# A change to a kernel

A Trainium2 kernel in raw Bass for eight cores. Each change is traced through the code before it is run; then its result is given, and at the end why.

## The inputs

From the reference program:

~~~python
D_MODEL = 1024
BATCH = 8
SEQ = 4096
DEPTH = 2
MEM_LEN = 256
BLOCK = 128
DIFF_HEADS = 8
DIFF_DK = 64
DIFF_DV = 2 * DIFF_DK
SWA_HEADS = 8
SWA_KV_HEADS = 2
SWA_HD = 64
WINDOW = 128
MEM_HEADS = 4
MEM_HD = 128
N_BRANCH = 3
D_FF = 2816
NEG_INF = -1e30
EPS = 1e-6
DIFF_QK_W = DIFF_HEADS * 2 * DIFF_DK
DIFF_V_W = DIFF_HEADS * DIFF_DV
SWA_Q_W = SWA_HEADS * SWA_HD
SWA_KV_W = SWA_KV_HEADS * SWA_HD
MEM_Q_W = MEM_HEADS * MEM_HD
GATE_W = N_BRANCH * D_MODEL
IN_SIZES = [DIFF_QK_W, DIFF_QK_W, DIFF_V_W, SWA_Q_W, SWA_KV_W, SWA_KV_W, MEM_Q_W, GATE_W]
IN_SPLITS = [int(v) for v in np.cumsum(IN_SIZES)[:-1]]
IN_W = int(sum(IN_SIZES))
kernel_name = "hybrid_gated_diffattn_swa_mem_macaron"
def setup_inputs(seed: int = 0) -> dict:
    key = jax.random.key(seed)
    ks = jax.random.split(key, 24)
    L, D, F = DEPTH, D_MODEL, D_FF
    def w(k, shape, fan_in):
        return jax.random.normal(k, shape, jnp.float32) * (fan_in ** -0.5)
    def gain(k, shape):
        return 1.0 + 0.01 * jax.random.normal(k, shape, jnp.float32)
    return {
        "x": jax.random.normal(ks[0], (BATCH, SEQ, D), jnp.float32),
        "mem": jax.random.normal(ks[1], (BATCH, MEM_LEN, D), jnp.float32),
        "ffn1_norm": gain(ks[2], (L, D)),
        "ffn1_wi": w(ks[3], (L, D, 2 * F), D),
        "ffn1_wo": w(ks[4], (L, F, D), F),
        "mix_norm": gain(ks[5], (L, D)),
        "w_in": w(ks[6], (L, D, IN_W), D),
        "diff_lambda": 0.1 * jax.random.normal(ks[7], (L, 4, DIFF_DK), jnp.float32),
        "diff_subnorm": gain(ks[8], (L, DIFF_DV)),
        "swa_sinks": 0.5 * jax.random.normal(ks[9], (L, SWA_HEADS), jnp.float32),
        "mem_norm": gain(ks[10], (L, D)),
        "w_mem_kv": w(ks[11], (L, D, 2 * MEM_Q_W), D),
        "w_br_diff": w(ks[12], (L, DIFF_V_W, D), DIFF_V_W),
        "w_br_swa": w(ks[13], (L, SWA_Q_W, D), SWA_Q_W),
        "w_br_mem": w(ks[14], (L, MEM_Q_W, D), MEM_Q_W),
        "w_out": w(ks[15], (L, D, D), D),
        "ffn2_norm": gain(ks[16], (L, D)),
        "ffn2_wi": w(ks[17], (L, D, 2 * F), D),
        "ffn2_wo": w(ks[18], (L, F, D), F),
        "final_norm": gain(ks[19], (D,)),
    }
~~~

## The kernel

This version passes the check below. Parts that the changes do not touch are left out, as marked.

~~~python
import math
import numpy as np
from contextlib import ExitStack
import concourse.bass as bass
import concourse.mybir as mybir
from concourse.bass_utils import run_bass_kernel_spmd
F32 = mybir.dt.float32
BF16 = mybir.dt.bfloat16
ALU = mybir.AluOpType
AF = mybir.ActivationFunctionType
D = 1024
S = 4096
# ... lines 13 to 18 left out
T = 512
NT = S // T
KC = D // 128
NJ = DFF // 128
NJP = NJ // 2
NEG = -30000.0
# ... lines 25 to 29 left out
TOT = 196608
VS = 130
OR = 129
# ... lines 33 to 35 left out
class Res:
    __slots__ = ("name", "writers", "readers", "base", "dead")
    def __init__(self, name="", base=()):
        self.name = name
        self.writers = []
        self.readers = []
        self.base = list(base)
        self.dead = False
# ... lines 44 to 52 left out
class Rec:
    def __init__(self, nc, stack):
        self.nc = nc
        self.ops = {e: [] for e in ENGS}
        self.esem = {e: stack.enter_context(nc.semaphore("s_" + e)) for e in ENGS if e != "sp"}
# ... lines 58 to 64 left out
    def op(self, eng, fn, reads=(), writes=(), dma=False, over=()):
# ... lines 66 to 112 left out
    def plan(self):
        seen = {e: {} for e in ENGS}
        esem = set(id(s) for s in self.esem.values())
        for o in self.seq:
# ... lines 117 to 124 left out
            for k, (sem, val, d) in want.items():
                if any(x is not d and x.snap.get(k, 0) >= val for _, _, x in want.values()):
                    continue
                o.waits.append((sem, val))
# ... lines 129 to 137 left out
    def emit(self):
# ... lines 139 to 150 left out
        with nc.Block() as block:
            def run(ename):
                def body(eng):
                    for o in self.ops[ename]:
# ... lines 155 to 158 left out
                        ins = o.fn(eng)
                        if o.dma:
                            ins.then_inc(o.tok[0], 16)
                        elif o.needed:
                            ins.then_inc(o.tok[0], 1)
# ... lines 164 to 172 left out
        self.res = res
        self.lo = lo
# ... lines 175 to 177 left out
class Mem:
# ... lines 179 to 183 left out
    def span(self, off, size, mir=None):
        mir = self.mir if mir is None else mir
        lo = TOT - off - size if mir else off
# ... lines 187 to 190 left out
    def alloc(self, off, size, name, mir=None):
        lo, hi = self.span(off, size, mir)
# ... lines 193 to 209 left out
        res = Res(name, base)
# ... lines 211 to 214 left out
    def free(self, *bufs):
        for b in bufs:
            for e in self.live:
                if e[2] is b.res:
                    e[3] = True
        for f in self.on_free:
            f()
class Loader:
    def __init__(self, mem):
        self.mem = mem
        self.q = []
    def add(self, off, size, fn, mir=None, ready=None):
        lo, hi = self.mem.span(off, size, mir)
        self.q.append((lo, hi, fn, ready))
    def pump(self):
        while self.q:
            lo, hi, fn, ready = self.q[0]
# ... lines 232 to 237 left out
def mm_group(ps, pairs, start=True, stop=True, skip=False):
    def fn(e):
        ins = None
        n = len(pairs)
        for i, (l, r) in enumerate(pairs):
            ins = e.matmul(ps, lhsT=l, rhs=r, start=(start and i == 0), stop=(stop and i == n - 1),
                           skip_group_check=skip)
        return ins
    return fn
# ... lines 247 to 252 left out
def _build(nc, stack):
    rec = Rec(nc, stack)
    g = Ctx()
    g.nc, g.rec = nc, rec
    def din(name, shape, dt=F32):
        return nc.dram_tensor(name, list(shape), dt, kind="ExternalInput").ap()
    def scr(name, shape, dt):
        return nc.dram_tensor(name, list(shape), dt, kind="Internal").ap()
# ... lines 261 to 296 left out
    def sb(name, shape, dt):
        return stack.enter_context(nc.sbuf_tensor(name, list(shape), dt))
    g.BIG = sb("BIG", [128, TOT // 2], BF16)
    g.mem = Mem(g.BIG)
    g.wl = Loader(g.mem)
    g.al = Loader(g.mem)
    g.mem.on_free = [g.wl.pump, g.al.pump]
    g.PS = stack.enter_context(nc.psum_tensor("PS", [128, 4096], F32))
    g.psum = [g.PS[:, i * 512:(i + 1) * 512] for i in range(8)]
    g.psr = [Res("ps%d" % i) for i in range(8)]
    g.W = {}
    g.rc = Res("const")
# ... lines 309 to 315 left out
    g.nhalf = g.small[:, 60:64]
    rec.op("dve", lambda e: e.memset(g.nhalf, -0.5), writes=[g.rc])
    g.qpat = sb("qpat_sb", [128, T], BF16)
# ... lines 319 to 344 left out
    rec = g.rec
# ... lines 346 to 362 left out
        mem = g.mem
# ... lines 364 to 377 left out
        g, rec = self.g, self.g.rec
# ... lines 379 to 391 left out
def prologue(g):
    rec, mem, sm = g.rec, g.mem, g.small
    mem.mir = False
# ... lines 395 to 443 left out
    for l in range(DEPTH):
# ... lines 445 to 447 left out
        for a in range(2):
# ... lines 449 to 454 left out
            rec.op("dve", lambda e, x=x, b=b, c=c, km=km: e.scalar_tensor_tensor(out=x.ap, in0=b.f32,
                                                                                 scalar=sm[:, c:c + 1], in1=km.f32,
                                                                                 op0=ALU.mult, op1=ALU.mult),
                   reads=[b.res, r_st, km.res], writes=[x.res])
            rec.op("sp", lambda e, x=x, l=l, a=a: e.dma_start(out=g.MN[l, a * 128:(a + 1) * 128, :], in_=x.ap),
                   reads=[x.res], writes=[g.r_MN[l]], dma=True)
        mem.free(km)
def load_T(g, buf, src, t, r_src, nw, c0=0, nc8=8, n=T):
    assert len(r_src.writers) == nw, (r_src.name, t, len(r_src.writers), nw)
    out = buf.ap[:, c0 * n:(c0 + nc8) * n].rearrange("p (c n) -> p c n", c=nc8)
    g.rec.op("sp", lambda e: e.dma_start(out=out, in_=src, transpose=True) if t is None else
             e.dma_start(out=out, in_=src[t * T:(t + 1) * T, :], transpose=True),
             reads=[r_src], writes=[buf.res], dma=True)
def request_ffn(g, l, which, mir):
    rec, mem = g.rec, g.mem
# ... lines 470 to 472 left out
    for jp in range(NJP):
        off = OFF_FFN["wi"] + 8192 * jp
        def fn(jp=jp, off=off):
            b = mem.alloc(off, 8192, "wi", mir)
            g.W[("wi", key, jp)] = b
            v = b.ap.rearrange("p (c a n) -> p c a n", c=KC, a=2)
# ... lines 479 to 502 left out
def precast_ops(g, l, which):
    rec = g.rec
# ... lines 505 to 507 left out
    for jp in range(NJP):
        g.r_W16[("wi", key, jp)] = Res("W16")
        for a in range(2):
            def fn(jp=jp, a=a):
                dst = g.WI16[key][jp].rearrange("p (c a n) -> p c a n", c=KC, a=2)[:, :, a, :]
                c0 = a * DFF + jp * 256
                rec.op("pool", lambda e: e.dma_start(out=dst, in_=wi_d[:, :, c0:c0 + 256]),
                       writes=[g.r_W16[("wi", key, jp)]], dma=True)
            out.append(fn)
    for jp in range(NJP):
        g.r_W16[("wo", key, jp)] = Res("W16")
# ... lines 519 to 522 left out
        out.append(fn)
    return out
def ffn(g, l, which):
    rec, mem = g.rec, g.mem
# ... lines 527 to 530 left out
    mem.mir = mir
# ... lines 532 to 545 left out
    for t in range(NT):
# ... lines 547 to 551 left out
        for j in range(NJ):
            jp, jj = j // 2, j % 2
            wb = g.W[("wi", key, jp)]
            for part in range(2):
                pi = part * 2 + j % 2
                prs = []
                for c in range(KC):
                    o0 = c * 512 + part * 256 + jj * 128
                    prs.append((wb.ap[:, o0:o0 + 128], xb.ap[:, c * T:(c + 1) * T]))
                rec.op("pe", mm_group(g.psum[pi], prs), reads=[wb.res, xb.res], writes=[g.psr[pi]])
            sj, hj = sa[j % 2], hidb[j]
            rec.op("act", lambda e, j=j, sj=sj: e.activation(out=sj.f32, in_=g.psum[j % 2], func=AF.Silu),
                   reads=[g.psr[j % 2]], writes=[sj.res])
            rec.op("dve", lambda e, j=j, sj=sj, hj=hj: e.tensor_tensor(out=hj.ap, in0=sj.f32, in1=g.psum[2 + j % 2],
                                                                       op=ALU.mult),
# ... lines 567 to 569 left out
            if t == NT - 1 and jj == 1:
                mem.free(wb)
        if t >= NT - 2:
            mem.free(xb)
# ... lines 574 to 585 left out
        for s in range(4):
            b = rb[s]
            for n in range(2):
                pi = 4 + (2 * s + n) % 4
                for j0, j1 in ([(j, j + 1) for j in range(NJ)] if s == 0 and n == 0 else [(0, NJ)]):
                    prs, rd = [], []
                    for j in range(j0, j1):
                        wb = g.W[("wo", key, j // 2)]
                        o0 = (j % 2) * D + n * 512
                        prs.append((hidb[j].ap[:, s * 128:(s + 1) * 128], wb.ap[:, o0:o0 + 512]))
                        rd += [hidb[j].res, wb.res]
                    rec.op("pe", mm_group(g.psum[pi], prs, start=(j0 == 0), stop=(j1 == NJ)), reads=rd,
                           writes=[g.psr[pi]])
                ro = b.f32[:, n * 512:(n + 1) * 512]
                rec.op("dve", lambda e, ro=ro, pi=pi: e.scalar_tensor_tensor(out=ro, in0=g.psum[pi], scalar=0.5, in1=ro,
                                                                             op0=ALU.mult, op1=ALU.add),
# ... lines 602 to 604 left out
            if s + 2 < 4:
                rb.append(ld(s + 2))
# ... lines 607 to 609 left out
            else:
                rec.op("sp", lambda e, r0=r0, b=b: e.dma_start(out=g.R[r0:r0 + 128, :], in_=b.f32), reads=[b.res],
# ... lines 612 to 614 left out
        if t == NT - 1:
            mem.free(*[g.W[("wo", key, jp)] for jp in range(NJP)])
    mem.free(*(hidb + sa + rows.bufs()))
    g.rows = None
def final_rows(g, rows, b, kg, r0):
    rec = g.rec
    last = rows_norm(g, b.f32, b.res, rows, 0, kg, b.f32, b.res)
    def fin():
        last()
        g.rec.outs.append(rec.op("sp", lambda e: e.dma_start(out=g.out[r0:r0 + 128, :], in_=b.f32), reads=[b.res],
# ... lines 625 to 639 left out
def request_mix(g, l):
    rec, mem = g.rec, g.mem
# ... lines 642 to 645 left out
    def wsm():
        b = mem.alloc(O_WSM, KC * SM_W * 2, "wsm", mir)
        g.W[("wsm", l)] = b
        v = b.ap.rearrange("p (c n) -> p c n", c=KC)
# ... lines 650 to 652 left out
    def wkd():
        b = mem.alloc(O_WKD, KC * 256 * 2, "wkd", mir)
        g.W[("wkd", l)] = b
        v = b.ap.rearrange("p (c n) -> p c n", c=KC)
        for kv in range(2):
            for half in range(2):
                o = kv * 128 + half * 64
# ... lines 660 to 667 left out
    g.wl.add(O_WSM, KC * SM_W * 2, wsm, mir)
    g.wl.add(O_WKD, KC * 256 * 2, wkd, mir)
# ... lines 670 to 681 left out
    for t in range(1, NT):
        g.al.add(O_UT + 8192 * (7 - t), 8192, lambda t=t: ut(t), mir,
                 ready=(lambda: len(g.r_XN[NT - 1].writers) == 4 and g.rows is None) if t == 7 else None)
    def wd(h):
        b = mem.alloc(6144 * (7 - h), 6144, "wdiff", mir)
        g.W[("wd", l, h)] = b
        v = b.ap.rearrange("p (a c n) -> p a c n", a=3, c=KC)
        for a in range(3):
            c0 = a * 1024 + h * 128
            rec.op("pool", lambda e, a=a, c0=c0: e.dma_start(out=v[:, a, :, :], in_=wv[:, :, c0:c0 + 128]),
                   writes=[b.res], dma=True)
    for h in range(8):
        g.wl.add(6144 * (7 - h), 6144, lambda h=h: wd(h), mir)
def swa_mem(g, l):
    rec, mem, sm = g.rec, g.mem, g.small
    mir = l == 1
    mem.mir = mir
# ... lines 699 to 719 left out
    mv3 = mv.ap.rearrange("p (b n) -> p b n", n=VS)
# ... lines 721 to 728 left out
    def proj(t):
# ... lines 730 to 733 left out
        def q(cs):
            pi = pjbank()
            ps = g.psum[pi]
            rec.op("pe", mm_group(ps, [(Wsm(c, 3072 + cs * 128), U(c)) for c in range(KC)]),
                   reads=[wsm.res, g.uT[t].res], writes=[g.psr[pi]])
            o = cs * 1024
            rec.op("dve", lambda e: e.tensor_scalar(out=QZ[b].ap[0:64, o:o + T], in0=ps[0:64, :], scalar1=0.125,
                                                    scalar2=None, op0=ALU.mult), reads=[g.psr[pi]], writes=[QZ[b].res])
            rec.op("act", lambda e: e.mul(out=QZ[b].ap[64:128, o + T:o + 2 * T], in_=ps[64:128, :], mul=0.125),
                   reads=[g.psr[pi]], writes=[QZ[b].res])
        def k(kv):
            pi = pjbank()
            ps = g.psum[pi]
            rec.op("pe", mm_group(ps, [(wkd.ap[:, c * 256 + kv * 128:c * 256 + (kv + 1) * 128], U(c)) for c in range(KC)]),
                   reads=[wkd.res, g.uT[t].res], writes=[g.psr[pi]])
            kd = KD[t % 3]
            rec.op("dve", lambda e: e.tensor_copy(out=kd.ap[:, kv * T:(kv + 1) * T], in_=ps), reads=[g.psr[pi]],
                   writes=[kd.res])
        def v():
            pi = pjbank()
            ps = g.psum[pi]
            ub = g.uT[t].ap
            def mm(e):
                ins = None
                for blk in range(4):
                    for c in range(KC):
                        o = c * T + blk * 128
                        ins = e.matmul(ps[:, blk * 128:(blk + 1) * 128], lhsT=ub[:, o:o + 128], rhs=Wsm(c, 3712),
                                       start=(c == 0), stop=(c == KC - 1))
                return ins
            rec.op("pe", mm, reads=[wsm.res, g.uT[t].res], writes=[g.psr[pi]])
            vd = V1[t % 3].ap.rearrange("p (b n) -> p b n", n=V1W)[:, :, 0:64]
            rec.op("dve", lambda e: e.tensor_copy(out=vd, in_=ps.rearrange("p (b n) -> p b n", n=64)),
                   reads=[g.psr[pi]], writes=[V1[t % 3].res])
        def m(hm):
            pi = pjbank()
            ps = g.psum[pi]
            rec.op("pe", mm_group(ps, [(Wsm(c, 3840 + hm * 128), U(c)) for c in range(KC)]),
                   reads=[wsm.res, g.uT[t].res], writes=[g.psr[pi]])
            rec.op("act", lambda e: e.copy(out=QM[b].ap[:, hm * T:(hm + 1) * T], in_=ps), reads=[g.psr[pi]],
                   writes=[QM[b].res])
        for kv in range(2):
            out.append(lambda kv=kv: k(kv))
        out.append(v)
        for cs in range(4):
            out.append(lambda cs=cs: q(cs))
        for hm in range(4):
            out.append(lambda hm=hm: m(hm))
# ... lines 782 to 788 left out
    for hm in range(4):
        pi = pjbank()
        ps = g.psum[pi]
        rec.op("pe", mm_group(ps[:, 0:MEM], [(WM(c, hm * 128, 128), memT.ap[:, c * MEM:(c + 1) * MEM]) for c in range(KC)]),
               reads=[wm[0].res, wm[1].res, memT.res], writes=[g.psr[pi]])
        rec.op("dve", lambda e, hm=hm, ps=ps: e.tensor_copy(out=mk.ap[:, hm * MEM:(hm + 1) * MEM], in_=ps[:, 0:MEM]),
               reads=[g.psr[pi]], writes=[mk.res])
    for mc in range(2):
        pi = pjbank()
        ps = g.psum[pi]
        rec.op("pe", mm_group(ps, [(memT.ap[:, c * MEM + mc * 128:c * MEM + (mc + 1) * 128], WM(c, 512, 512))
                                   for c in range(KC)]),
               reads=[wm[0].res, wm[1].res, memT.res], writes=[g.psr[pi]])
        rec.op("dve", lambda e, mc=mc, ps=ps: e.tensor_copy(out=mv3[:, 4 * mc:4 * mc + 4, 0:128],
                                                            in_=ps.rearrange("p (b n) -> p b n", n=128)),
               reads=[g.psr[pi]], writes=[mv.res])
    mem.free(wm[0], wm[1], memT)
# ... lines 806 to 808 left out
    dens = [(sm[:, 32 + 4 * i:36 + 4 * i], Res("den")) for i in range(2)]
    denm = [(sm[:, 8 + 2 * i:10 + 2 * i], Res("denm")) for i in range(2)]
# ... lines 811 to 817 left out
    def emit_qk(it, i, t):
        b = t % 2
        sb_i = i % 2
        Sb = g.psum[sb_i]
        p = P[i % 4]
        if it[0] == "s":
            _, qb, cs = it
            kv = cs // 2
            n = 4 * t + qb
            ws = (1,) if n == 0 else (0, 1)
            def qk(e):
                ins = None
                first = True
                for hh in range(2):
                    for w in ws:
                        o = cs * 1024 + hh * T + qb * 128
                        ins = e.matmul(Sb[:, hh * 256 + w * 128:hh * 256 + (w + 1) * 128], lhsT=kblk(kv, n - 1 + w),
                                       rhs=QZ[b].ap[:, o:o + 128], start=first, stop=False, skip_group_check=True)
                        first = False
                mb = C_SWAMB + 2 * cs * 256
                if n == 0:
                    for hh in range(2):
                        ins = e.matmul(Sb[:, hh * 256 + 128:hh * 256 + 256], lhsT=g.identb,
                                       rhs=g.cb[:, mb + hh * 256 + 128:mb + hh * 256 + 256], start=False, stop=(hh == 1),
                                       skip_group_check=True)
                else:
                    ins = e.matmul(Sb, lhsT=g.identb, rhs=g.cb[:, mb:mb + 512], start=False, stop=True,
                                   skip_group_check=True)
                return ins
            rd = [QZ[b].res, KD[(n // 4) % 3].res, g.rc]
            if n > 0:
                rd.append(KD[((n - 1) // 4) % 3].res)
# ... lines 850 to 857 left out
        else:
            _, hm, mc = it
            rec.op("pe", mm_group(Sb, [(mk.ap[:, hm * MEM + mc * 128:hm * MEM + (mc + 1) * 128],
# ... lines 861 to 865 left out
    def emit_pv(it, i, t):
        p = P[i % 4]
        if it[0] == "s":
            _, qb, cs = it
            kv = cs // 2
            n = 4 * t + qb
# ... lines 872 to 875 left out
            def pv(e):
                ins = None
                for hh in range(2):
                    r = (cs % 2) * 2 + hh
                    for w in ws:
                        ins = e.matmul(g.psum[bk][:, r * 65:(r + 1) * 65],
                                       lhsT=p.ap[:, hh * 256 + w * 128:hh * 256 + (w + 1) * 128],
                                       rhs=vblk(kv, n - 1 + w), start=(r == 0 and w == ws[0]), stop=(w == 1),
                                       skip_group_check=True)
                return ins
            rd = [p.res, V1[(n // 4) % 3].res]
            if n > 0:
                rd.append(V1[((n - 1) // 4) % 3].res)
            rec.op("pe", pv, reads=rd, writes=[g.psr[bk]])
            if cs % 2 == 1:
# ... lines 891 to 893 left out
                o3 = g.psum[bk][:, 0:260].rearrange("p (h n) -> p h n", n=65)
# ... lines 895 to 897 left out
                o = qb * 512 + h0 * 64
                rec.op("dve", lambda e: e.tensor_tensor(
                    out=osb.ap[:, o:o + 256].rearrange("p (h n) -> p h n", n=64), in0=o3[:, :, 0:64],
                    in1=den[:, 0:4].unsqueeze(2).to_broadcast([128, 4, 64]), op=ALU.mult),
                    reads=[g.psr[bk], r_den], writes=[osb.res])
        else:
# ... lines 904 to 906 left out
            for half in range(2):
                bk = 2 + (nob[0] - 1 + half) % 4
                def pvm(e, half=half, bk=bk):
                    ins = None
                    for q2 in range(2):
                        qb = half * 2 + q2
                        ins = e.matmul(g.psum[bk][:, q2 * OR:(q2 + 1) * OR], lhsT=p.ap[:, qb * 128:(qb + 1) * 128],
                                       rhs=mv.ap[:, (mc * 4 + hm) * VS:(mc * 4 + hm) * VS + OR],
                                       start=(mc == 0 and q2 == 0), stop=(mc == 1), skip_group_check=True)
                    return ins
                rec.op("pe", pvm, reads=[p.res, mv.res], writes=[g.psr[bk]])
                if mc == 1:
                    den, r_den = denm[nden[1] % 2]
                    nden[1] += 1
                    o3 = g.psum[bk][:, 0:2 * OR].rearrange("p (h n) -> p h n", n=OR)
                    rec.op("dve", lambda e, o3=o3, den=den: e.reciprocal(out=den, in_=o3[:, :, 128]), reads=[g.psr[bk]],
                           writes=[r_den])
                    ov = omb.ap.rearrange("p (q n) -> p q n", q=4)[:, half * 2:half * 2 + 2, hm * 128:(hm + 1) * 128]
                    rec.op("dve", lambda e, o3=o3, ov=ov, den=den: e.tensor_tensor(
                        out=ov, in0=o3[:, :, 0:128], in1=den.unsqueeze(2).to_broadcast([128, 2, 128]),
                        op=ALU.mult), reads=[g.psr[bk], r_den], writes=[omb.res])
    for t in range(NT):
        items = [("s", qb, cs) for qb in range(4) for cs in range(4)] + [("m", hm, mc) for hm in range(4) for mc in range(2)]
        fill = proj(t + 1) if t + 1 < NT else []
        nf = len(fill)
        if t == NT - 1:
            mem.free(wsm, wkd)
            att_begin(g, l)
        for i, it in enumerate(items):
            emit_qk(it, nit[0] + i, t)
            while fill and (nf - len(fill)) * 22 <= i * nf:
                fill.pop(0)()
# ... lines 939 to 943 left out
        rec.op("sp", lambda e, r0=r0: e.dma_start(out=g.OS[r0:r0 + T, :].rearrange("(q p) n -> p q n", p=128),
                                                  in_=osb.ap.rearrange("p (q n) -> p q n", q=4)),
               reads=[osb.res], writes=[g.r_OS[t]], dma=True)
        rec.op("sp", lambda e, r0=r0: e.dma_start(out=g.OM[r0:r0 + T, :].rearrange("(q p) n -> p q n", p=128),
                                                  in_=omb.ap.rearrange("p (q n) -> p q n", q=4)),
               reads=[omb.res], writes=[g.r_OM[t]], dma=True)
    mem.free(*(P + KD + V1 + QZ + QM + [mk, mv, osb, omb]))
O_KA = 114688
O_VH = 147456
O_QA = 164096
# ... lines 954 to 961 left out
def ka_init(g, l, kb):
    rec, mem = g.rec, g.mem
    out = []
    for m in range(2):
        b = mem.alloc(O_KA + 16384 * kb + 8192 * m, 8192, "KA")
        lo = 64 * (1 - m)
        rec.op("pool", lambda e, b=b, lo=lo: e.memset(b.ap[lo:lo + 64, :], 0.0), writes=[b.res])
        rec.op("pool", lambda e, b=b, lo=lo: e.dma_start(out=b.ap[lo:lo + 3, :], in_=g.kpat_d[:, :]), writes=[b.res],
               dma=True, over=[b.res])
        out.append(b)
    return out
def att_begin(g, l):
    g.KA = [ka_init(g, l, 0), None]
def diff_attention(g, l):
    rec, mem, sm = g.rec, g.mem, g.small
    mir = l == 1
    mem.mir = mir
    li = 0.8 - 0.6 * math.exp(-0.3 * l)
    g.KA[1] = ka_init(g, l, 1)
    KA = g.KA
    KAr = [[Res("KA", [(w, True) for m in range(2) for w in KA[kb][m].res.writers]) for t in range(NT)] for kb in range(2)]
    Vh = [mem.alloc(O_VH + 8320 * b, 8320, "Vh") for b in range(2)]
    for b in range(2):
        v3 = Vh[b].ap.rearrange("p (k n) -> p k n", n=VS)
        rec.op("pool", lambda e, v3=v3: e.memset(v3[:, :, 128:VS], 1.0), writes=[Vh[b].res])
    Vr = [[Res("Vh", [(w, True) for w in Vh[b].res.writers]) for t in range(NT)] for b in range(2)]
    NQ = 3
    QA = [[mem.alloc(O_QA + 2048 * b + 1024 * m, 1024, "QA") for m in range(2)] for b in range(NQ)]
    for b in range(NQ):
        for m in range(2):
            lo = 64 * (1 - m)
            rec.op("dve", lambda e, b=b, m=m, lo=lo: e.memset(QA[b][m].ap[lo:lo + 64, :], 0.0), writes=[QA[b][m].res])
    Pd = [mem.alloc(O_PD + 2048 * b, 2048, "Pd") for b in range(NPD)]
    Osb = [mem.alloc(O_OSB + 4128 * b, 4128, "Osb") for b in range(2)]
    Ab = mem.alloc(O_A, 4096, "A")
    t0 = mem.alloc(O_T0, 2048, "t0")
    on = [mem.alloc(O_ON + 1024 * b, 1024, "on") for b in range(2)]
    rsb = [mem.alloc(O_RS + 128 * b, 128, "rs") for b in range(2)]
    rec.op("sp", lambda e: e.dma_start(out=g.dgain[:], in_=g.dsub_d[l].partition_broadcast(128)),
           writes=[g.r_dgain], dma=True)
    rec.op("dve", lambda e: e.tensor_scalar(out=g.dgain[:], in0=g.dgain[:], scalar1=1.0 - li, scalar2=None, op0=ALU.mult),
# ... lines 1003 to 1008 stand in the diff
    def O(r):
        o = (4 + r // 3) * 512 + (r % 3) * OR
        return g.PS[:, o:o + OR]
    def wd(h, a, c):
        o = a * 1024 + c * 128
        return g.W[("wd", l, h)].ap[:, o:o + 128]
    def pieces(h, t, pis=(PJ, PJ, PJ)):
        kb = h % 2
        qb = (h * NT + t) % NQ
# ... lines 1018 to 1073 stand in the diff
        for qt in range(NT):
            for kb in range(4 * (qt + 1)):
# ... lines 1076 to 1091 stand in the diff
            f()
    pre = precast_ops(g, l, 1) + (precast_ops(g, l + 1, 0) if l + 1 < DEPTH else [])
    npre = len(pre)
    request_merge(g, l)
    request_ffn(g, l, 1, not mir)
    pending = []
    def pv(h, qt, kb, pb):
        hb = h % 2
        j0 = max(kb - 4 * qt, 0)
        for bk in range(3):
            rs_ = [r for r in range(3 * bk, min(3 * bk + 3, 8)) if r // 2 >= j0]
            if not rs_:
                continue
            def mm(e, rs_=rs_):
                ins = None
                for r in rs_:
                    j, m = r // 2, r % 2
                    ins = e.matmul(O(r), lhsT=Pd[pb].ap[:, m * T + j * 128:m * T + (j + 1) * 128],
                                   rhs=Vh[hb].ap[:, kb * VS:kb * VS + OR], start=(kb == 0 and r % 3 == 0),
                                   stop=(kb == 4 * qt + j), skip_group_check=True)
                return ins
            rec.op("pe", mm, reads=[Pd[pb].res, Vr[hb][kb // 4]], writes=[g.psr[4 + bk]])
        dl = kb - 4 * qt
        if dl >= 1:
            evict(dl - 1, nep[0] % 2)
        if dl == 3:
            epilogue(h, qt)
    def evict(bk, eb):
        n = 3 if bk < 2 else 2
        rec.op("dve", lambda e: e.tensor_copy(out=Osb[eb].f32[:, bk * 3 * OR:(bk * 3 + n) * OR],
                                              in_=g.psum[4 + bk][:, 0:n * OR]),
               reads=[g.psr[4 + bk]], writes=[Osb[eb].res])
    nep = [0]
    def epilogue(h, qt):
# ... lines 1126 to 1133 left out
        def e1():
            rec.op("dve", lambda e: e.reciprocal(out=r8[:, 0:8], in_=O3[:, :, 128]), reads=[Osb[eb].res], writes=[r_rs])
            rec.op("dve", lambda e: e.tensor_scalar(out=rl[:, :, 1], in0=rl[:, :, 1], scalar1=lam, scalar2=None,
                                                    op0=ALU.mult), reads=[r_rs, g.r_sm], writes=[r_rs])
            rec.op("dve", lambda e: e.tensor_tensor(out=A3, in0=O3[:, :, 0:128],
                                                    in1=r8[:, 0:8].unsqueeze(2).to_broadcast([128, 8, 128]), op=ALU.mult),
                   reads=[Osb[eb].res, r_rs], writes=[Ab.res])
        def e2():
            rec.op("dve", lambda e: e.tensor_tensor(out=t03, in0=A4[:, :, 0, :], in1=A4[:, :, 1, :], op=ALU.add),
                   reads=[Ab.res], writes=[t0.res])
            rec.op("pool", lambda e: e.tensor_tensor(out=Ab.f32[:, 0:512], in0=t0.f32, in1=t0.f32, op=ALU.mult),
                   reads=[t0.res], writes=[Ab.res])
        def e3():
            rec.op("dve", lambda e: e.reduce_sum(out=r8[:, 8:12], in_=A3[:, 0:4, :], axis=mybir.AxisListType.X),
                   reads=[Ab.res], writes=[r_rs])
            rec.op("pool", lambda e: e.tensor_scalar(out=r8[:, 8:12], in0=r8[:, 8:12], scalar1=1.0 / 128, scalar2=EPS,
                                                     op0=ALU.mult, op1=ALU.add), reads=[r_rs], writes=[r_rs])
            rec.op("pool", lambda e: e.tensor_tensor(out=r8[:, 12:16], in0=r8[:, 8:12], in1=g.nhalf, op=ALU.pow),
                   reads=[r_rs, g.rc], writes=[r_rs])
        def e4(js):
            for j in js:
                rec.op("dve", lambda e, j=j: e.scalar_tensor_tensor(
                    out=on[eb].ap[:, j * 128:(j + 1) * 128], in0=t0.f32[:, j * 128:(j + 1) * 128],
                    scalar=r8[:, 12 + j:13 + j], in1=g.dgain[:], op0=ALU.mult, op1=ALU.mult),
                    reads=[t0.res, r_rs, g.r_dgain], writes=[on[eb].res])
            if js[-1] == 3:
                r0 = qt * T
                rec.op("sp", lambda e: e.dma_start(
                    out=g.OD[r0:r0 + T, h * 128:(h + 1) * 128].rearrange("(j p) n -> p j n", p=128),
                    in_=on[eb].ap.rearrange("p (j n) -> p j n", j=4)), reads=[on[eb].res], writes=[g.r_OD[qt]], dma=True)
        pending.append((nst[0] + 1, e1))
        pending.append((nst[0] + 2, e2))
        pending.append((nst[0] + 4, e3))
        pending.append((nst[0] + 6, lambda: e4((0, 1))))
        pending.append((nst[0] + 7, lambda: e4((2, 3))))
    nst = [0]
    queue = []
    for i, (h, qt, kb) in enumerate(steps):
# ... lines 1172 to 1177 stand in the diff
        qb = (h * NT + qt) % NQ
        dl = kb - 4 * qt
        c0 = 128 * dl if dl > 0 else 0
        def qk(e):
            ins = None
            for m in range(2):
                Sb = Sslot[sl][:, m * T:(m + 1) * T]
                ins = e.matmul(Sb[:, c0:T], lhsT=KA[hb][m].ap[:, kb * 128:(kb + 1) * 128], rhs=QA[qb][m].ap[:, c0:T],
                               start=True, stop=(dl < 0), skip_group_check=True)
                if dl >= 0:
                    ins = e.matmul(Sb[:, c0:c0 + 128], lhsT=g.identb, rhs=g.tri, start=False, stop=True,
                                   skip_group_check=True)
            return ins
        rec.op("pe", mk_qk(KA, QA, Sslot, g, hb, sl, qb, kb, dl, c0),
               reads=[KAr[hb][kb // 4], QA[qb][0].res, QA[qb][1].res, g.rc], writes=r_S[sl])
        bias = 2.0 ** (-(h + 1)) * 128.0 * dl
        rec.op("act", lambda e, pb=pb, c0=c0, bias=bias, sl=sl: e.activation(
            out=Pd[pb].ap.rearrange("p (m n) -> p m n", m=2)[:, :, c0:T],
            in_=Sslot[sl].rearrange("p (m n) -> p m n", m=2)[:, :, c0:T], func=AF.Exp, bias=bias),
# ... lines 1197 to 1204 stand in the diff
        if len(queue) > LAG:
            pv(*queue.pop(0))
    while queue:
        nst[0] += 1
        pv(*queue.pop(0))
    while pending:
        pending.pop(0)[1]()
    for b in KA[0] + KA[1]:
        pass
    for kb in range(2):
        for m in range(2):
            for t in range(NT):
                KA[kb][m].res.readers += KAr[kb][t].readers
                KA[kb][m].res.writers += KAr[kb][t].writers
    for b in range(2):
        for t in range(NT):
            Vh[b].res.readers += Vr[b][t].readers
            Vh[b].res.writers += Vr[b][t].writers
    mem.free(*(KA[0] + KA[1] + Vh + [q for qq in QA for q in qq] + Pd + Osb + [Ab, t0] + on + rsb))
def mk_qk(KA, QA, Sslot, g, hb, sl, qb, kb, dl, c0):
    def qk(e):
        ins = None
        for m in range(2):
            Sb = Sslot[sl][:, m * T:(m + 1) * T]
            ins = e.matmul(Sb[:, c0:T], lhsT=KA[hb][m].ap[:, kb * 128:(kb + 1) * 128], rhs=QA[qb][m].ap[:, c0:T],
                           start=True, stop=(dl < 0), skip_group_check=True)
            if dl >= 0:
                ins = e.matmul(Sb[:, c0:c0 + 128], lhsT=g.identb, rhs=g.tri, start=False, stop=True,
                               skip_group_check=True)
        return ins
    return qk
O_BR = (81920, 86016, 73728, 77824, 65536, 69632, 106496, 110592)
O_M2WO = 90112
O_U = (49152, 114688)
O_ODT = (57344, 122880)
O_OSMT = (188416, 131072)
O_MG = 139264
O_SG = 147456
O_M = 159744
OFF_M2 = {"rt": (165888, 169984, 174080, 184320), "junk": 178176, "xr": (180224, 182272)}
def request_merge(g, l):
    rec, mem = g.rec, g.mem
    mir = l == 1
    wv = g.w_in[l].rearrange("(c p) n -> p c n", p=128)
    def wg(oc):
        b = mem.alloc(6144 * (7 - oc), 6144, "wg", mir)
        g.W[("wg", l, oc)] = b
        v = b.ap.rearrange("p (a c n) -> p a c n", a=3, c=KC)
# ... lines 1253 to 1290 left out
    g.al.add(O_ODT[0], 8192, od0, mir, ready=lambda: len(g.r_OD[0].writers) == 8 and not g.r_OD[0].readers)
    g.al.add(O_U[0], 8192, u0, mir)
def merge(g, l):
    rec, mem = g.rec, g.mem
    mir = l == 1
    mem.mir = mir
# ... lines 1297 to 1301 left out
    def lo(b, t):
        load_T(g, mos[b], g.OS, t, g.r_OS[t], 1, 0, 4)
        load_T(g, mos[b], g.OM, t, g.r_OM[t], 1, 4, 4)
    lo(0, 0)
# ... lines 1306 to 1314 left out
    def gates(t, oc):
# ... lines 1316 to 1318 left out
        for br in range(3):
            s = sg[nsg[0] % 6]
            nsg[0] += 1
            out.append(s)
            rec.op("pe", mm_group(g.psum[br], [(w.ap[:, br * 1024 + c * 128:br * 1024 + (c + 1) * 128],
                                                mu[b].ap[:, c * T:(c + 1) * T]) for c in range(KC)]),
                   reads=[w.res, mu[b].res], writes=[g.psr[br]])
            rec.op("act", lambda e, br=br, s=s: e.activation(out=s.f32, in_=g.psum[br], func=AF.Sigmoid),
                   reads=[g.psr[br]], writes=[s.res])
        return out
    def branches(t, oc, sgs):
        b = t % 2
        w = g.W[("br", l, oc)]
        for br, k0, nk, src, o in ((0, 0, 8, mod[b], 0), (1, 8, 4, mos[b], 0), (2, 12, 4, mos[b], 4)):
            rec.op("pe", mm_group(g.psum[3 + br], [(w.ap[:, (k0 + k) * 128:(k0 + k + 1) * 128],
                                                    src.ap[:, (o + k) * T:(o + k + 1) * T]) for k in range(nk)]),
                   reads=[w.res, src.res], writes=[g.psr[3 + br]])
        for br in range(3):
            rec.op("dve", lambda e, br=br: e.tensor_tensor(out=mm_[br].f32, in0=g.psum[3 + br], in1=sgs[br].f32,
                                                           op=ALU.mult),
# ... lines 1339 to 1344 left out
    for t in range(NT):
        b = t % 2
        lastt = t == NT - 1
        if t + 1 < NT:
# ... lines 1349 to 1351 left out
            lo(nb, t + 1)
        rb = [rows.load(g.R[t * T + s * 128:t * T + (s + 1) * 128, :], [g.r_R[t][s]]) for s in range(2)]
        sgs = pre
        for oc in range(KC):
            branches(t, oc, sgs)
            if lastt:
                mem.free(g.W[("br", l, oc)], g.W[("wg", l, oc)])
            if oc + 1 < KC:
# ... lines 1360 to 1362 left out
        if t == NT - 2:
            mem.free(mu[0], mod[0], mos[0])
# ... lines 1365 to 1370 left out
        for s in range(4):
            if s + 2 < 4:
                rb.append(rows.load(g.R[t * T + (s + 2) * 128:t * T + (s + 3) * 128, :], [g.r_R[t][s + 2]]))
            bf = rb[s]
            for n in range(2):
                pi = 6 + n
                rec.op("pe", mm_group(g.psum[pi], [(mg[k].ap[:, s * 128:(s + 1) * 128],
# ... lines 1378 to 1380 left out
                rec.op("dve", lambda e, ro=ro, pi=pi: e.tensor_tensor(out=ro, in0=g.psum[pi], in1=ro, op=ALU.add),
# ... lines 1382 to 1385 left out
            rec.op("sp", lambda e, r0=r0, bf=bf: e.dma_start(out=g.R[r0:r0 + 128, :], in_=bf.f32), reads=[bf.res],
# ... lines 1387 to 1389 left out
    mem.free(*([mu[1], mod[1], mos[1], wob] + mg + sg + mm_ + rows.bufs()))
    g.rows = None
def make_consts():
# ... lines 1393 to 1397 left out
    for h in range(8):
        sl = 2.0 ** (-(h + 1))
        prev = np.where(j > i, -sl * (i + 128 - j), NEG)
        cur = np.where(j <= i, -sl * (i - j), NEG)
        c[:, C_SWAMB + h * 256: C_SWAMB + h * 256 + 128] = prev
        c[:, C_SWAMB + h * 256 + 128: C_SWAMB + (h + 1) * 256] = cur
    il = np.arange(T)
    qpat = np.stack([-(il - il % 2), -(il % 2), np.ones(T)]).astype(np.float32)
    ks = np.arange(S)
    kpat = np.stack([np.ones(S), np.ones(S), ks % 128]).astype(np.float32)
    return c, qpat, kpat
def make_in_maps(inp):
# ... lines 1410 to 1422 left out
    shared["cf32"], shared["qpat"], shared["kpat"] = make_consts()
    maps = []
    for b in range(NB):
# ... lines 1426 to 1428 left out
        maps.append(m)
# ... lines 1430 to 1432 left out
    res = run_bass_kernel_spmd(nc, make_in_maps(inp), core_ids=list(range(NB)))
    return np.stack([np.asarray(r["out"]) for r in res.results], axis=0).astype(np.float32)
~~~

## The check

Each version is built for the chip and then run in the instruction-level simulator with its race detector on. The run must end, and the outputs must be finite and agree with the reference within bounds. A version can fail by a data race, a semaphore race, a deadlock, NaN or inf, wrong values, a read of memory that it has not written, or a refusal by the build. The simulator fills memory that was never written with NaN and refuses most reads of bytes that still belong to an earlier tile. The race detector takes semaphore waits and drains, with what follows from them, as order. Queue order serves between TensorE's matmuls and transposes, except in the row-tile case below; on another engine it does not order a compute instruction's write after an earlier compute instruction's read, whatever the distance. It also counts as data races, when nothing orders them, two engines on one PSUM bank and 32-partition quadrant, reads included; two matmuls from different row tiles of one tiling mode into one bank and quadrant; and two Pool instructions in which different Q7 cores both read or both write the same 16 partitions, the cores being counted from each operand's start partition. A wait on an engine's compute instruction covers its earlier compute instructions. Most reads of SBUF or PSUM bytes last written under another tensor's name are refused, padding included.

## Change 1, to the kernel above

~~~diff
--- before.py
+++ after.py
@@ -1003,6 +1003,7 @@
            reads=[g.r_dgain], writes=[g.r_dgain])
     lam = sm[:, l * 4 + 2:l * 4 + 3]
     PJ = 7
+    NPC = 5
     qhead = [None] * NQ
     Sslot = [g.PS[:, 0:1024], g.PS[:, 1024:2048]]
     r_S = [[g.psr[0], g.psr[1]], [g.psr[2], g.psr[3]]]
@@ -1018,56 +1019,54 @@
         u = g.uT[t]
         w = g.W[("wd", l, h)]
         out = []
-        def kq(a, p):
+        def unit(a, mms, drain, skip):
             pi = pis[a]
-            ps = g.psum[pi]
-            rec.op("pe", mm_group(ps, [(wd(h, a, c), u.ap[:, c * T:(c + 1) * T]) for c in (2 * p, 2 * p + 1)],
-                                  start=(p == 0), stop=(p == 3)), reads=[w.res, u.res], writes=[g.psr[pi]])
-            if p < 3:
-                return
-            if a == 1:
+            cut = [round(len(mms) * i / NPC + 0.001) for i in range(NPC + 1)]
+            def piece(i):
+                part = mms[cut[i]:cut[i + 1]]
+                def mm(e):
+                    ins = None
+                    for o, l, r, st, sp in part:
+                        ins = e.matmul(g.psum[pi][:, o:o + r.shape[-1]], lhsT=l, rhs=r, start=st, stop=sp,
+                                       skip_group_check=skip)
+                    return ins
+                rec.op("pe", mm, reads=[w.res, u.res], writes=[g.psr[pi]])
+                if i == NPC - 1:
+                    drain(g.psum[pi], pi)
+            return [lambda i=i: piece(i) for i in range(NPC)]
+        def k_out(ps, pi):
+            for m in range(2):
+                rec.op("dve", lambda e, m=m: e.tensor_copy(
+                    out=KA[kb][m].ap[64 * m:64 * m + 64, t * T:(t + 1) * T], in_=ps[64 * m:64 * m + 64, :]),
+                    reads=[g.psr[pi]], writes=[KAr[kb][t]])
+        def q_out(ps, pi):
+            if qhead[qb] != h:
+                qhead[qb] = h
                 for m in range(2):
-                    rec.op("dve", lambda e, m=m: e.tensor_copy(
-                        out=KA[kb][m].ap[64 * m:64 * m + 64, t * T:(t + 1) * T], in_=ps[64 * m:64 * m + 64, :]),
-                        reads=[g.psr[pi]], writes=[KAr[kb][t]])
-            else:
-                if qhead[qb] != h:
-                    qhead[qb] = h
-                    for m in range(2):
-                        lo = 64 * (1 - m)
-                        rec.op("dve", lambda e, m=m, lo=lo: e.tensor_scalar(
-                            out=QA[qb][m].ap[lo:lo + 3, :], in0=g.qpat[lo:lo + 3, :], scalar1=2.0 ** (-(h + 1)),
-                            scalar2=None, op0=ALU.mult), reads=[g.rc], writes=[QA[qb][m].res], over=[QA[qb][m].res])
-                for m in range(2):
-                    rec.op("dve", lambda e, m=m: e.tensor_scalar(out=QA[qb][m].ap[64 * m:64 * m + 64, :],
-                                                                 in0=ps[64 * m:64 * m + 64, :], scalar1=0.125,
-                                                                 scalar2=None, op0=ALU.mult),
-                           reads=[g.psr[pi]], writes=[QA[qb][m].res])
-                if h == 7:
-                    mem.free(u)
-                if t == 7:
-                    mem.free(w)
-        def vp(p):
-            pi = pis[2]
-            ps = g.psum[pi]
-            blk = p
-            def mm(e):
-                ins = None
-                for c in range(KC):
-                    ins = e.matmul(ps[:, blk * 128:(blk + 1) * 128], lhsT=u.ap[:, c * T + blk * 128:c * T + (blk + 1) * 128],
-                                   rhs=wd(h, 2, c), start=(c == 0), stop=(c == KC - 1), skip_group_check=True)
-                return ins
-            rec.op("pe", mm, reads=[w.res, u.res], writes=[g.psr[pi]])
-            if p == 3:
-                dst = Vh[kb].ap.rearrange("p (k n) -> p k n", n=VS)[:, 4 * t:4 * t + 4, 0:128]
-                rec.op("dve", lambda e: e.tensor_copy(out=dst, in_=ps.rearrange("p (k n) -> p k n", n=128)),
-                       reads=[g.psr[pi]], writes=[Vr[kb][t]])
-        for p in range(4):
-            out.append(lambda p=p: kq(1, p))
-        for p in range(4):
-            out.append(lambda p=p: vp(p))
-        for p in range(4):
-            out.append(lambda p=p: kq(0, p))
+                    lo = 64 * (1 - m)
+                    rec.op("dve", lambda e, m=m, lo=lo: e.tensor_scalar(
+                        out=QA[qb][m].ap[lo:lo + 3, :], in0=g.qpat[lo:lo + 3, :], scalar1=2.0 ** (-(h + 1)),
+                        scalar2=None, op0=ALU.mult), reads=[g.rc], writes=[QA[qb][m].res], over=[QA[qb][m].res])
+            for m in range(2):
+                rec.op("dve", lambda e, m=m: e.tensor_scalar(out=QA[qb][m].ap[64 * m:64 * m + 64, :],
+                                                             in0=ps[64 * m:64 * m + 64, :], scalar1=0.125,
+                                                             scalar2=None, op0=ALU.mult),
+                       reads=[g.psr[pi]], writes=[QA[qb][m].res])
+            if h == 7:
+                mem.free(u)
+            if t == 7:
+                mem.free(w)
+        def v_out(ps, pi):
+            dst = Vh[kb].ap.rearrange("p (k n) -> p k n", n=VS)[:, 4 * t:4 * t + 4, 0:128]
+            rec.op("dve", lambda e: e.tensor_copy(out=dst, in_=ps.rearrange("p (k n) -> p k n", n=128)),
+                   reads=[g.psr[pi]], writes=[Vr[kb][t]])
+        def kq_mm(a):
+            return [(0, wd(h, a, c), u.ap[:, c * T:(c + 1) * T], c == 0, c == KC - 1) for c in range(KC)]
+        v_mm = [(b * 128, u.ap[:, c * T + b * 128:c * T + (b + 1) * 128], wd(h, 2, c), c == 0, c == KC - 1)
+                for b in range(4) for c in range(KC)]
+        out += unit(1, kq_mm(1), k_out, False)
+        out += unit(2, v_mm, v_out, True)
+        out += unit(0, kq_mm(0), q_out, False)
         return out
     steps = []
     for h in range(8):
@@ -1076,16 +1075,18 @@
                 steps.append((h, qt, kb))
     HS = 144
     LEAD = 50
+    idle = [0]
     fill = []
     for h in range(8):
         for t in range(NT):
             due = h * HS + 2 * t * (t + 1)
             for i, f in enumerate(pieces(h, t)) if not (h == 0 and t < 3) else ():
-                plan = min(h * HS - LEAD + (t * 12 + i) * HS / 96.0, due - 14 + i)
-                if i >= 8:
+                un, k = i // NPC, i % NPC
+                plan = h * HS - LEAD + (t * 3 + un) * (NPC + 1) + k
+                if un == 2:
                     hp, tp = (h, t - NQ) if t >= NQ else (h - 1, t - NQ + NT)
                     plan = max(plan, hp * HS + 2 * (tp + 1) * (tp + 2))
-                fill.append((plan, due, h, t, f))
+                fill.append((plan, due, k, t, f))
     n0 = 0
     for t in range(3):
         for f in pieces(0, t, ((3 * t) % 4, (3 * t + 1) % 4, (3 * t + 2) % 4)):
@@ -1172,6 +1173,7 @@
         nst[0] = i
         while fill and fill[0][1] <= i:
             fill.pop(0)[4]()
+            idle[0] = i + 1
         hb = h % 2
         sl = i % 2
         pb = i % NPD
@@ -1197,8 +1199,11 @@
             reads=r_S[sl], writes=[Pd[pb].res])
         while pending and pending[0][0] <= i:
             pending.pop(0)[1]()
-        if fill and fill[0][0] <= i:
-            fill.pop(0)[4]()
+        if fill and fill[0][0] <= i and (fill[0][2] > 0 or idle[0] <= i):
+            f = fill.pop(0)
+            f[4]()
+            if f[2] == NPC - 1:
+                idle[0] = i + 2
         if pre and (npre - len(pre)) * (6 * HS) <= i * npre:
             pre.pop(0)()
         queue.append((h, qt, kb, pb))
~~~

### Trace

1. The hunks, in order.
- Hunk 1 adds `NPC = 5`.
- Hunk 2 replaces `kq` and `vp` by `unit`, which cuts a matmul list into 5 pieces on `g.psum[pis[a]]` and drains after the last through `k_out`, `v_out`, `q_out` into `KA`, `Vh`, `QA`. `pieces` returns 15 closures instead of 12.
- Hunk 3 adds `idle`, changes `plan`, drops the cap `due - 14 + i`, and stores `k` at index 2.
- Hunk 4 sets `idle[0] = i + 1` after a forced pop.
- Hunk 5 gates the planned pop: a unit starts only if `idle[0] <= i`, and its last piece sets `idle[0] = i + 2`.

2. Do the cuts cover all matmuls? For K and Q, `len(mms)` is 8: 0.001, 1.601, 3.201, 4.801, 6.401, 8.001 round to 0, 2, 3, 5, 6, 8, so parts of 2, 1, 2, 1, 2. For V it is 32: 0, 6, 13, 19, 26, 32, so parts of 6, 7, 6, 7, 6. No part is empty, so `ins` is never `None`, and every matmul runs once, in list order.

3. Operands and flags. `kq_mm` gives `o = 0` with `r` 512 wide, the whole bank, `c == 0` as start and `c == KC - 1` as stop, as the old `p == 0`, `p == 3` pairs gave. `v_mm` gives `o = b * 128` with `r = wd(h, 2, c)` 128 wide: columns 0:128 up to 384:512, lhsT `u.ap[:, c*T + b*128 : ...]`, the old slices. Do cuts inside a block break accumulation? Block 0 is matmuls 0 to 7, cut at 6. The Trainium skill, PSUM — Partial Sum Buffer, states that `first_mm` clears the written-bits of the bank, not the data, and that matmuls start and complete in program order. Block 1's start is matmul 8, after block 0's last, so each group ends before the next opens. `part` is local to `piece(i)` and `pi` to `unit`, so the late `mm` binds correctly.

4. Can another group enter bank 7 between pieces? `fill` is popped only from the front, in the order K, V, Q per (h, t). `O(r)` uses banks 4 to 6 (r = 7 gives 4 + 2), `Sslot` banks 0 to 3. The drain carries `reads=[g.psr[pi]]`, the next unit's first piece `writes=[g.psr[pi]]`. The body of `Rec.op` is left out; the declared sets and call order per resource equal the old ones. The up-front loop for h = 0, t < 3 iterates over the whole list with its own `pis`; two of its lines are not printed, and the printed ones do not depend on 12.

5. Is anything produced too late? `while fill and fill[0][1] <= i` runs before `mk_qk` of step i and ignores `idle`. `due = h*144 + 2t(t+1)` is the first step of (h, qt = t), since the tiles before it take 4+8+...+4t steps; it grows along the list. So K, V and Q of (h, t) are recorded before their first reader. Losing `due - 14 + i` can only delay pieces up to that loop.

6. The planned schedule. `plan = 144h - 50 + 18t + 6un + k`; a head spans 8 × 18 = 144 = `HS`. Against `due` (relative 0, 4, 12, 24, 40, 60, 84, 112), Q ends at plan -34, -16, 2, 20, 38, 56, 74, 92. A unit occupies 5 steps, and `idle = i + 2` leaves one free step, so unit starts are at least 6 apart and a lag does not shrink except by forced pops. For h = 0: t = 3 runs K at 4 to 8, V at 10 to 14, Q at 16 to 20; t = 7 ends at 92. Head 1 starts at 94.

7. Is K overwritten while head h-2 still reads it? `KA[kb]` with `kb = h % 2` is written no earlier than 144h - 46, a step of head h-1, which reads the other copy. Head h-2's last score is step 144h - 145, and its last `pv` follows by `LAG` steps (value left out). The earliest V drain is at 144h - 40; the old one stood near 144h - 50 + 10.5, the same place. No overlap arises.

8. Is `QA[qb]` overwritten early? `qb = (8h + t) % 3`; its previous owner is three tiles back, `(hp, tp)`, whose last score is step `hp*144 + 2(tp+1)(tp+2) - 1`. The `max` under `un == 2` holds all five Q pieces (i = 10 to 14, as 8 to 11 before) to the step after that. Relative to head h: t = 0 gives tp = 5, bound -60, plan -38; t = 1 gives tp = 6, bound -32, plan -20; t = 2 gives tp = 7, bound 0, plan -2, raised to 0. So Q of t = 2 runs at 0 to 4, due 12. A forced pop comes at `due`, later than the bound in every case (t = 2: 12 > 0; t = 7: 112 > 60). `q_out` is therefore recorded after the last reader and carries `writes=[QA[qb][m].res]`.

9. The lag from step 8 is 2 steps for h ≥ 1. t = 3: K 6 to 10, V 12 to 16, Q 18 to 22, due 24. t = 4: 24 to 40, the last Q piece would fall at 40, which is `due`; the forced loop pops it before that step's score and sets `idle = 41`. t = 5: K planned at 40 fails `idle[0] <= 40`, starts at 41, Q ends at 57, due 60. t = 6 ends at 75, t = 7 at 93, with `idle = 95`. The next head starts at -49 relative; t = 0 ends at -33, t = 1 at -15, t = 2 has K at -13, V at -7 to -3, Q at 0. The pattern repeats, and for h = 7 `fill` is empty at 1008 + 93, before the last step 1151.

10. Frees. `mem.free(u)` and `mem.free(w)` stay in `q_out`, after the last PE piece reading them. They move later: old t = 7 ended near -50 + 142 capped by 112 - 14 + 11 = 92; new is 93. `request_merge` loads such as `wg` reuse the `wdiff` offsets through `pump`, whose body is left out; all frees still fall inside the step loop, before `merge`. `qhead` logic is unchanged. Nothing printed reads `fill[..][2]` as `h` any more.

11. DVE neighbours. The drains now fall at other steps among `evict` and the epilogue, but touch bank 7, `KAr`, `Vr`, `QA` only; `k_out` reads quadrants of bank 7 on DVE alone. No new tensor, space or engine appears.

12. Weighing. The arithmetic and flags match, and only the recording order shifts. The riskiest access is `q_out` writing `QA[qb]` for t = 2, closed by `plan = max(plan, hp * HS + 2 * (tp + 1) * (tp + 2))`; the t = 4 tie is closed by the `due` loop. The forecast is a pass.

Verdict before the run: it passes the check (chance of passing: 90 in 100).

### Result

The version passed the check. It also gave the right result on a Trainium2 chip.

## Why change 1 passed

A near version failed with a data race:

~~~text
PsumBankConflict: PSUM bank conflict (core 0): DVE READ(PS) and the earlier PE WRITE(PS) both use PSUM bank 7, partitions 0-31, and nothing orders them: the earlier instruction is PE instruction #6644 and engine DVE is only synchronized with PE instructions through #6636.
Prior Instruction I-7461 :  PE Matmult out=[dt.float32@PS_set+3840:[[4096, 128], [1, 256]]] in=[dt.bfloat16@BIG_set+57088:[[98304, 128], [1, 256]], dt.bfloat16@BIG_set+23424:[[98304, 128], [1, 128]]] start_tensor_calc=False stop_tensor_calc=True tile_size=(128, 128) tile_position=(0, 0)  update:S[s_pe]++1
[cut]
~~~

From that version to this one (the hunks that bear on the fault; 6 others are left out):

~~~diff
--- before.py
+++ after.py
@@ -1013,13 +1014,5 @@
         o = a * 1024 + c * 128
         return g.W[("wd", l, h)].ap[:, o:o + 128]
-    HB = 256
-    r_half = [Res("pjh0", [(x, True) for x in g.psr[PJ].writers + g.psr[PJ].readers]),
-              Res("pjh1", [(x, True) for x in g.psr[PJ].writers + g.psr[PJ].readers])]
-    nhalf = [0]
-    def half():
-        k = nhalf[0] % 2
-        nhalf[0] += 1
-        return g.psum[PJ][:, k * HB:(k + 1) * HB], r_half[k]
-    def pieces(h, t):
+    def pieces(h, t, pis=(PJ, PJ, PJ)):
         kb = h % 2
         qb = (h * NT + t) % NQ
@@ -1027,21 +1020,25 @@
         w = g.W[("wd", l, h)]
         out = []
-        cur = [None]
-        def kq(a, hf, p):
-            if p == 0:
-                cur[0] = half()
-            ps, r_ps = cur[0]
-            rec.op("pe", mm_group(ps, [(wd(h, a, c), u.ap[:, c * T + hf * HB:c * T + (hf + 1) * HB])
-                                       for c in range(4 * p, 4 * p + 4)], start=(p == 0), stop=(p == 1), skip=True),
-                   reads=[w.res, u.res], writes=[r_ps])
-            if p == 0:
-                return
-            o = hf * HB
-            if a == 1:
-                for m in range(2):
-                    rec.op("dve", lambda e, m=m: e.tensor_copy(
-                        out=KA[kb][m].ap[64 * m:64 * m + 64, t * T + o:t * T + o + HB], in_=ps[64 * m:64 * m + 64, :]),
-                        reads=[r_ps], writes=[KAr[kb][t]])
-                return
+        def unit(a, mms, drain, skip):
+            pi = pis[a]
+            cut = [round(len(mms) * i / NPC + 0.001) for i in range(NPC + 1)]
+            def piece(i):
+                part = mms[cut[i]:cut[i + 1]]
+                def mm(e):
+                    ins = None
+                    for o, l, r, st, sp in part:
+                        ins = e.matmul(g.psum[pi][:, o:o + r.shape[-1]], lhsT=l, rhs=r, start=st, stop=sp,
+                                       skip_group_check=skip)
+                    return ins
+                rec.op("pe", mm, reads=[w.res, u.res], writes=[g.psr[pi]])
+                if i == NPC - 1:
+                    drain(g.psum[pi], pi)
+            return [lambda i=i: piece(i) for i in range(NPC)]
+        def k_out(ps, pi):
+            for m in range(2):
+                rec.op("dve", lambda e, m=m: e.tensor_copy(
+                    out=KA[kb][m].ap[64 * m:64 * m + 64, t * T:(t + 1) * T], in_=ps[64 * m:64 * m + 64, :]),
+                    reads=[g.psr[pi]], writes=[KAr[kb][t]])
+        def q_out(ps, pi):
             if qhead[qb] != h:
                 qhead[qb] = h
@@ -1052,39 +1049,23 @@
                         scalar2=None, op0=ALU.mult), reads=[g.rc], writes=[QA[qb][m].res], over=[QA[qb][m].res])
             for m in range(2):
-                rec.op("dve", lambda e, m=m: e.tensor_scalar(out=QA[qb][m].ap[64 * m:64 * m + 64, o:o + HB],
+                rec.op("dve", lambda e, m=m: e.tensor_scalar(out=QA[qb][m].ap[64 * m:64 * m + 64, :],
                                                              in0=ps[64 * m:64 * m + 64, :], scalar1=0.125,
                                                              scalar2=None, op0=ALU.mult),
-                       reads=[r_ps], writes=[QA[qb][m].res])
-            if hf == 1:
-                if h == 7:
-                    mem.free(u)
-                if t == 7:
-                    mem.free(w)
-        def vp(hf, p):
-            if p == 0:
-                cur[0] = half()
-            ps, r_ps = cur[0]
-            blk = 2 * hf + p
-            def mm(e):
-                ins = None
-                for c in range(KC):
-                    ins = e.matmul(ps[:, p * 128:(p + 1) * 128], lhsT=u.ap[:, c * T + blk * 128:c * T + (blk + 1) * 128],
-                                   rhs=wd(h, 2, c), start=(c == 0), stop=(c == KC - 1), skip_group_check=True)
-                return ins
-            rec.op("pe", mm, reads=[w.res, u.res], writes=[r_ps])
-            if p == 1:
-                b0 = 4 * t + 2 * hf
-                dst = Vh[kb].ap.rearrange("p (k n) -> p k n", n=VS)[:, b0:b0 + 2, 0:128]
-                rec.op("dve", lambda e: e.tensor_copy(out=dst, in_=ps.rearrange("p (k n) -> p k n", n=128)),
-                       reads=[r_ps], writes=[Vr[kb][t]])
-        for hf in range(2):
-            for p in range(2):
-                out.append(lambda hf=hf, p=p: kq(1, hf, p))
-        for hf in range(2):
-            for p in range(2):
-                out.append(lambda hf=hf, p=p: vp(hf, p))
-        for hf in range(2):
-            for p in range(2):
-                out.append(lambda hf=hf, p=p: kq(0, hf, p))
+                       reads=[g.psr[pi]], writes=[QA[qb][m].res])
+            if h == 7:
+                mem.free(u)
+            if t == 7:
+                mem.free(w)
+        def v_out(ps, pi):
+            dst = Vh[kb].ap.rearrange("p (k n) -> p k n", n=VS)[:, 4 * t:4 * t + 4, 0:128]
+            rec.op("dve", lambda e: e.tensor_copy(out=dst, in_=ps.rearrange("p (k n) -> p k n", n=128)),
+                   reads=[g.psr[pi]], writes=[Vr[kb][t]])
+        def kq_mm(a):
+            return [(0, wd(h, a, c), u.ap[:, c * T:(c + 1) * T], c == 0, c == KC - 1) for c in range(KC)]
+        v_mm = [(b * 128, u.ap[:, c * T + b * 128:c * T + (b + 1) * 128], wd(h, 2, c), c == 0, c == KC - 1)
+                for b in range(4) for c in range(KC)]
+        out += unit(1, kq_mm(1), k_out, False)
+        out += unit(2, v_mm, v_out, True)
+        out += unit(0, kq_mm(0), q_out, False)
         return out
     steps = []
~~~

The easiest place to break was PSUM bank 7 (`PJ`), where each unit's DVE drain is followed by the next unit's matmuls. The rule comes from the check's description, and the Trainium skill, PSUM — Partial Sum Buffer, agrees: two engines on one bank and quadrant collide even at different columns, so the guard must cover the bank. Here one resource does: `piece` has `writes=[g.psr[pi]]`, and `k_out`, `v_out` and `q_out` have `reads=[g.psr[pi]]`. Since `fill` is popped only from the front, every drain is recorded before the next unit's first piece, which then waits for it.

The near version split the bank with `HB = 256` and gave each half its own resource, `r_half`. `half()` alternates, so matmuls into one half declared nothing in common with the drain of the other. The message fits: I-7461 writes `PS_set+3840`, which is 7 × 512 + 256, the upper half of bank 7, 256 wide, without start and with stop, the last matmul of a `kq` group. The DVE read is not named; it is likely the `tensor_copy` of the lower half into `KA`. DVE was synchronized through #6636 and the write is #6644, a gap of 8, likely one group of 8 matmuls. This version also gave the right result on the chip.

The trace in hindsight. Step 4 decided it: drain and next unit share `g.psr[pi]`.

Step 4, "two of its lines are not printed": the whole loop, `f()` included, is printed.

Step 10, "capped by 112 - 14 + 11 = 92": that sum is 109 and does not bind. The old plan 92.5 popped at 93, so "move later" fails for t = 7.

Step 11, "bank 7, `KAr`, `Vr`, `QA` only": `q_out` also reads `g.qpat`.

Step 12, "closed by `plan = max(...)`": for t = 2 it raises only plans -2 and -1. `q_out` comes with plan 2, already past the last reader at -1 (removal not run).

Steps 4, 7 and 10 rested on the left-out `Rec.op`, `LAG` and `pump`; the run settles them.

To carry over. When a change recuts matmul groups and their drains on a PSUM bank, check that the PE writes and the DVE reads name one resource for the whole bank. Separate resources for column halves of a bank leave the two engines unordered on it, unless another wait or drain, with what follows from it, orders them.
